# A change to a kernel

A Trainium2 kernel in raw Bass. Each change is traced through the code before it is run; then its result is given, and at the end why.

## The inputs

From the reference program:

~~~python
D_MODEL = 1024
BATCH = 1
SEQ = 512
DEPTH = 2
N_MIXERS = 2
MEM_LEN = 256
EPS = 1e-6
HG_HEADS = 8
HG_DIM = D_MODEL // HG_HEADS
HG_WIDTH = HG_HEADS * HG_DIM
HG_CHUNK = 64
GM_CHUNK = 128
GM_GROUPS = 8
GM_WIDTH = 2 * D_MODEL
GM_GROUP_DIM = GM_WIDTH // GM_GROUPS
XA_HEADS = 4
XA_DIM = D_MODEL // XA_HEADS
XA_WIDTH = XA_HEADS * XA_DIM
D_FF = 2816
N_HGRN = (DEPTH + 1) // 2
N_GMLP = DEPTH // 2
HG_IN = 4 * HG_WIDTH + XA_WIDTH
GM_IN = 2 * GM_WIDTH + XA_WIDTH
kernel_name = "hybrid_hgrn2_gmlp_memory_macaron"
_drawn_inputs = setup_inputs
def setup_inputs(seed: int = 0) -> dict:
    key = jax.random.key(seed)
    ks = iter(jax.random.split(key, 32))
    def nrm(shape, scale):
        return jax.random.normal(next(ks), shape, jnp.float32) * scale
    def gain(shape):
        return 1.0 + nrm(shape, 0.05)
    return {
        "x": nrm((BATCH, SEQ, D_MODEL), 1.0),
        "mem": nrm((BATCH, MEM_LEN, D_MODEL), 1.0),
        "mem_norm": gain((D_MODEL,)),
        "lb_logits": nrm((DEPTH + 1, HG_WIDTH), 0.1),
        "ffn1_norm": gain((DEPTH, D_MODEL)),
        "ffn1_w_in": nrm((DEPTH, D_MODEL, 2 * D_FF), D_MODEL ** -0.5),
        "ffn1_w_out": nrm((DEPTH, D_FF, D_MODEL), D_FF ** -0.5),
        "mix_norm": gain((DEPTH, D_MODEL)),
        "mem_w_kv": nrm((DEPTH, D_MODEL, 2 * XA_WIDTH), D_MODEL ** -0.5),
        "hgrn_w_in": nrm((N_HGRN, D_MODEL, HG_IN), D_MODEL ** -0.5),
        "hgrn_gnorm": gain((N_HGRN, HG_DIM)),
        "hgrn_w_out": nrm((N_HGRN, HG_WIDTH + XA_WIDTH, D_MODEL), (HG_WIDTH + XA_WIDTH) ** -0.5),
        "gmlp_w_in": nrm((N_GMLP, D_MODEL, GM_IN), D_MODEL ** -0.5),
        "gmlp_ln_g": gain((N_GMLP, GM_WIDTH)),
        "gmlp_ln_b": nrm((N_GMLP, GM_WIDTH), 0.02),
        "gmlp_w_s": nrm((N_GMLP, GM_GROUPS, GM_CHUNK, GM_CHUNK), GM_CHUNK ** -0.5),
        "gmlp_b_s": 1.0 + nrm((N_GMLP, GM_GROUPS, GM_CHUNK), 0.1),
        "gmlp_w_out": nrm((N_GMLP, GM_WIDTH + XA_WIDTH, D_MODEL), (GM_WIDTH + XA_WIDTH) ** -0.5),
        "ffn2_norm": gain((DEPTH, D_MODEL)),
        "ffn2_w_in": nrm((DEPTH, D_MODEL, 2 * D_FF), D_MODEL ** -0.5),
        "ffn2_w_out": nrm((DEPTH, D_FF, D_MODEL), D_FF ** -0.5),
        "final_norm": gain((D_MODEL,)),
    }
def setup_inputs(seed=0):
    import zlib
    import numpy as np
    out = dict(_drawn_inputs(seed))
    spreads = {}
    factors = {'mem_norm': 8.0,
     'lb_logits': 49.357,
     'gmlp_ln_g': 18.53,
     'gmlp_ln_b': 46.871,
     'hgrn_gnorm': 5.54,
     'gmlp_b_s': 6.622,
     'ffn2_norm': 6.035}
    for name, (base, spread) in spreads.items():
        noise = np.random.default_rng([zlib.crc32(name.encode()), seed]).standard_normal(out[name].shape)
        drawn = base * np.exp(spread * noise) if base else spread * noise
        out[name] = __import__('jax').numpy.asarray(drawn.astype(out[name].dtype))
    for name, factor in factors.items():
        out[name] = (out[name] * factor).astype(out[name].dtype)
    return out
~~~

## The kernel

This version passes the check below. Parts that the changes do not touch are left out, as marked.

~~~python
from contextlib import ExitStack
import numpy as np
import concourse.bass as bass
from concourse import mybir
from concourse.alu_op_type import AluOpType as ALU
F32 = mybir.dt.float32
F32R = mybir.dt.float32r
I32 = mybir.dt.int32
ACT = mybir.ActivationFunctionType
AX_X = mybir.AxisListType.X
P = 128
EPS = 1e-6
D = 1024
DB = D // P
T = 512
MEM = 256
MB = MEM // P
# ... lines 18 to 28 left out
KU = 8
LANES = 4
VECTORS = (("mem_norm", DB), ("ffn1_norm", 2 * DB), ("mix_norm", 2 * DB), ("ffn2_norm", 2 * DB),
           ("final_norm", DB), ("lb_logits", 3 * DB), ("hgrn_gnorm", 1), ("gmlp_ln_g", GB), ("gmlp_ln_b", GB))
ROWS = {}
_at = 0
for _name, _n in VECTORS:
    ROWS[_name] = _at
    _at += _n
NROWS = _at
# ... lines 39 to 50 left out
def hybrid_trunk(nc, a, out):
# ... lines 52 to 59 left out
    def blocks_of(w):
        return w.rearrange("(kb p) c -> p kb c", p=P)
# ... lines 62 to 69 left out
    GAINS = [ROWS["ffn1_norm"], ROWS["mix_norm"], ROWS["ffn2_norm"],
             ROWS["ffn1_norm"] + DB, ROWS["mix_norm"] + DB, ROWS["ffn2_norm"] + DB, ROWS["final_norm"]]
    k_scratch = nc.dram_tensor("k_scratch", (16, P, MEM), F32).ap()
    v_scratch = nc.dram_tensor("v_scratch", (16, P, MEM), F32).ap()
    KV_QUADS = ("k", "k", "v", "v", "k", "k", "v", "v")
    def kv_turn_of(it):
        return KV_QUADS[:it].count(KV_QUADS[it])
    with ExitStack() as ctx:
        def sb(name, shape, dt=F32):
            return ctx.enter_context(nc.sbuf_tensor(name, shape, dt))
        sems = {}
        def sem(name):
            if name not in sems:
                sems[name] = ctx.enter_context(nc.semaphore(name))
            return sems[name]
        x = sb("x", [P, DB, T])
# ... lines 86 to 89 left out
        ident = sb("ident", [P, P])
        ones = sb("ones", [P, P])
        vecs = sb("vecs", [P, NROWS])
# ... lines 93 to 97 left out
        q_row = sb("q_row", [P, P])
        small = sb("small", [P, 96])
        with nc.sbuf_tensor("h_hi", [P, DB, T], F32R) as h_hi, nc.sbuf_tensor("h_lo", [P, DB, T], F32R) as h_lo:
            pass
        out_rows = sb("out_rows", [P, 2 * DB, T])[:, 0:DB, :].rearrange("p b t -> p (b t)").rearrange(
            "p (tb c) -> p tb c", tb=TB)
        with nc.sbuf_tensor("act_hi", [P, 24, T], F32R) as act_hi, nc.sbuf_tensor("act_lo", [P, 24, T], F32R) as act_lo:
            pass
        work = sb("work", [P, 48, T])
        acc = [ctx.enter_context(nc.psum_tensor(f"acc{i}", [P, T], F32)) for i in range(LANES)]
        mix = [ctx.enter_context(nc.psum_tensor(f"mix{i}", [P, T], F32)) for i in range(4)]
        sq_sum, sq_one = sq[:, 0, :], sq[:, 1, :]
# ... lines 110 to 116 stand in the diff
        def f32(ap):
            return ap.bitcast(F32)
        def loop(eng, lo, hi, body):
            if hi - lo == 1:
                body(lo)
            else:
                with eng.Fori(lo, hi) as it:
                    body(it)
        def stand_alone(eng):
            eng.sem_inc(sem("wait_passed"), 1)
        def ahead(q, j):
            return (q, j + 2) if j + 2 < LANES else (q + 1, j - 2)
# ... lines 129 to 141 left out
        class Attention:
            def __init__(self, layer, phase, kv_at, tmp_at):
                self.layer, self.ph = layer, phase
                self.kT = work[:, kv_at:kv_at + 4, :].rearrange("p b (k m) -> p (b k) m", k=2)
                self.v = work[:, kv_at + 4:kv_at + 8, :].rearrange("p h (mb c) -> p h mb c", mb=MB)
                self.qT = work[:, tmp_at:tmp_at + 4, :]
                self.p = work[:, tmp_at + 4:tmp_at + 6, :].rearrange("p b (k m) -> p (b k) m", k=2)
                self.pT = work[:, tmp_at + 6:tmp_at + 8, :]
            def load(self, pool):
# ... lines 151 to 154 left out
                b = DB * self.layer
                pool.dma_start(self.kT, k_scratch[b:b + DB].rearrange("b p m -> p b m")).then_inc(sem("kv_loaded"), 16)
                pool.dma_start(self.v.rearrange("p h mb c -> p (h mb) c"),
                               v_scratch[b:b + DB].rearrange("b p c -> p b c")).then_inc(sem("kv_loaded"), 16)
            def tensor(self, pe, s):
                if s % 2 == 0 and 0 <= (s - 4) // 2 < XH and s >= 4:
# ... lines 161 to 163 left out
                    for dv in range(2):
                        for mb in range(MB):
                            m = pe.matmul(mix[2 + dv][:], self.v[:, h, mb, dv * P:(dv + 1) * P], self.pT[:, mb, :],
                                          start=(mb == 0), stop=(mb == MB - 1))
                    m.then_inc(sem("pv_done"), 1)
                if s % 2 == 0 and s >= 2 and (s - 2) // 2 < XH:
# ... lines 170 to 176 left out
                    for tb in range(TB):
                        for d in range(2):
                            m = pe.matmul(mix[tb // 2][:, (tb % 2) * MEM:(tb % 2 + 1) * MEM],
# ... lines 180 to 182 left out
                if s % 2 == 1 and s >= 3 and (s - 3) // 2 < XH:
# ... lines 184 to 188 left out
                    for mb in range(MB):
                        for tb in range(TB):
                            m = pe.transpose(mix[2 + mb][:, tb * P:(tb + 1) * P],
                                             self.p[:, tb, mb * P:(mb + 1) * P], ident[:])
                    m.then_inc(sem("p_turned"), 1)
            def vector(self, dve, s):
                if 1 <= s <= 2 * XH:
# ... lines 196 to 199 left out
                    dve.tensor_tensor(self.qT[:, u % 4, :], acc[u % LANES][:], rstd[:], ALU.mult).then_inc(acc_read, 1)
                if s % 2 == 1 and s >= 3 and (s - 3) // 2 < XH:
# ... lines 202 to 204 left out
                    for b in range(2):
                        dve.tensor_reduce(mx[:, 2 * b:2 * b + 2], mix[b][:].rearrange("p (k m) -> p k m", k=2), AX_X,
                                          ALU.max).then_inc(sem("max_done"), 1)
                    dve.wait_ge(sem("max_done"), 2 * (n + 1))
                    dve.tensor_scalar(neg, mx, -XSCALE, None, ALU.mult).then_inc(sem("neg_max_ready"), 1)
                if s % 2 == 1 and s >= 5 and (s - 5) // 2 < XH:
                    h = (s - 5) // 2
                    n = XH * self.layer + h
                    for dv in range(2):
                        b = 16 + 2 * h + dv
                        dve.wait_ge(sem("o_mem_hi"), 2 * n + dv + 1)
                        dve.tensor_tensor(act_lo[:, b, :], mix[2 + dv][:], f32(act_hi[:, b, :]),
                                          ALU.subtract).then_inc(sem("o_mem_lo"), 1)
                if s % 2 == 1 and s >= 3 and (s - 3) // 2 < XH:
# ... lines 219 to 222 left out
                    for tb in range(TB):
                        dve.tensor_scalar(self.p[:, tb, :], self.p[:, tb, :], inv[:, tb:tb + 1], None,
                                          ALU.mult).then_inc(sem("p_ready"), 1)
            def scalar(self, act, s):
                if s % 2 == 1 and s >= 5 and (s - 5) // 2 < XH:
# ... lines 228 to 230 left out
                    for dv in range(2):
                        act.activation(act_hi[:, 16 + 2 * h + dv, :], mix[2 + dv][:],
                                       ACT.Copy).then_inc(sem("o_mem_hi"), 1)
# ... lines 234 to 243 left out
                if s % 2 == 0 and s >= 4 and (s - 4) // 2 < XH:
# ... lines 245 to 249 left out
                    for mb in range(MB):
                        act.activation(self.pT[:, mb, :], mix[2 + mb][:], ACT.Copy).then_inc(sem("pT_ready"), 1)
        class Hgrn:
# ... lines 253 to 263 left out
            def tensor(self, pe, h, j, finish):
# ... lines 265 to 307 left out
                if j == 3:
                    pe.wait_ge(sem("o_squared"), n + 1)
                    pe.matmul(mix[2][:], ones[:], tmp[:, 4, :], start=True, stop=True).then_inc(sem("oss_done"), 1)
            def unit_of(self, h, j):
                return LANES * (self.ph.q0 + 2 + h) + j
            def vector(self, dve, h, j, own, mixer, finish):
                n = h - 1
                if j == 0:
                    if mixer:
                        dve.wait_ge(sem("khat_ready"), n + 1)
                        dve.wait_ge(unit_done, self.unit_of(h, 0))
                        dve.tensor_tensor(tmp[:, 2, :], acc[3][:], rstd[:], ALU.mult).then_inc(acc_read, 1)
                    if finish:
                        dve.wait_ge(sem("o_rstd"), n)
                        dve.scalar_tensor_tensor(tmp[:, 5, :], mix[1][:], vecs[:, ROWS["hgrn_gnorm"]:ROWS["hgrn_gnorm"] + 1],
                                                 tmp[:, 5, :], ALU.mult, ALU.mult).then_inc(sem("o_scaled"), 1)
                    if own:
# ... lines 325 to 327 left out
                        dve.tensor_tensor(tmp[:, 0, :], acc[0][:], rstd[:], ALU.mult).then_inc(acc_read, 1)
                    if mixer:
# ... lines 330 to 333 left out
                        dve.copy_predicated(self.a_m, self.mask, mix[2][:]).then_inc(sem("a_masked"), 1)
                    if finish:
                        dve.wait_ge(sem("o_hi"), n)
                        dve.tensor_tensor(act_lo[:, h - 2, :], tmp[:, 4, :], f32(act_hi[:, h - 2, :]),
                                          ALU.subtract).then_inc(sem("o_lo"), 1)
                if j == 2:
                    if own:
# ... lines 341 to 343 left out
                        dve.tensor_tensor(tmp[:, 2, :], acc[1][:], rstd[:], ALU.mult).then_inc(acc_read, 1)
                    if mixer:
                        dve.wait_ge(sem("kv_done"), n + 1)
                        for c in range(NCH - 1):
# ... lines 348 to 351 left out
                            else:
                                dve.wait_ge(sem("state_done"), (NCH - 1) * n + c)
                                dve.scalar_tensor_tensor(dst, self.state[:, P * (c - 1):P * c], self.decay[:, c:c + 1],
                                                         kv_c, ALU.mult, ALU.add).then_inc(sem("state_done"), 1)
# ... lines 356 to 362 left out
                if j == 3 and own:
                    dve.wait_ge(unit_done, self.unit_of(h, 3))
                    dve.tensor_tensor(self.vT, acc[2][:], rstd[:], ALU.mult).then_inc(acc_read, 1)
# ... lines 366 to 370 left out
                    dve.tensor_tensor(tmp[:, 2, :].rearrange("p (c t) -> p c t", t=CHUNK),
                                      b3[:, :, CHUNK - 1:CHUNK].to_broadcast([P, NCH, CHUNK]), b3,
                                      ALU.subtract).then_inc(sem("rest_ready"), 1)
# ... lines 374 to 379 left out
            def scalar(self, act, h, j, own, mixer, finish):
                n = h - 1
                g_at = self.ph.g0 + 2 * XH + LANES * h
                if j == 0:
                    if finish:
                        act.wait_ge(sem("oss_done"), n)
                        act.activation(tmp[:, 5, :], mix[2][:], ACT.Ln, bias=small[:, 40:41],
                                       scale=1.0 / P).then_inc(sem("o_log"), 1)
                        act.wait_ge(sem("o_log"), n)
                        act.activation(tmp[:, 5, :], tmp[:, 5, :], ACT.Exp, scale=-0.5).then_inc(sem("o_rstd"), 1)
                    if mixer:
                        act.wait_ge(acc_read, g_at)
                        act.activation(tmp[:, 3, :], tmp[:, 2, :], ACT.Exp, scale=-1.0).then_inc(sem("g_exp"), 1)
                        act.wait_ge(sem("g_exp"), n + 1)
                        act.activation(tmp[:, 3, :], tmp[:, 3, :], ACT.Identity, bias=ones[:, 0:1]).then_inc(sem("g_den"), 1)
                    if own:
                        act.wait_ge(acc_read, g_at + 1)
                        act.activation(tmp[:, 1, :], tmp[:, 0, :], ACT.Exp, scale=-1.0).then_inc(sem("q_exp"), 1)
                        act.wait_ge(sem("q_exp"), h + 1)
                        act.activation(tmp[:, 1, :], tmp[:, 1, :], ACT.Identity, bias=ones[:, 0:1]).then_inc(sem("q_den"), 1)
                    if mixer:
                        act.wait_ge(sem("v_turned"), n + 1)
                        act.activation(self.v_t, mix[3][:], ACT.Copy).then_inc(sem("v_t_ready"), 1)
                        act.wait_ge(sem("khat_turned"), n + 1)
                        act.activation(self.khat_t, mix[0][:], ACT.Copy).then_inc(sem("khat_t_ready"), 1)
                    if finish:
                        act.wait_ge(sem("o_gated"), n)
                        act.activation(act_hi[:, h - 2, :], tmp[:, 4, :], ACT.Copy).then_inc(sem("o_hi"), 1)
                if j == 2 and own:
                    act.wait_ge(acc_read, g_at + 2)
                    act.activation(tmp[:, 3, :], tmp[:, 2, :], ACT.Exp, scale=-1.0).then_inc(sem("f_exp"), 1)
# ... lines 411 to 414 left out
                if j == 3:
                    if mixer:
# ... lines 417 to 419 left out
                        act.activation(tmp[:, 4, :], mix[1][:], ACT.Square).then_inc(sem("o_squared"), 1)
                    if own:
                        act.wait_ge(sem("b_ready"), h + 1)
                        act.activation(self.eb, self.b, ACT.Exp).then_inc(sem("eb_ready"), 1)
                        act.activation(self.enb, self.b, ACT.Exp, scale=-1.0).then_inc(sem("enb_ready"), 1)
                        act.wait_ge(sem("rest_ready"), h + 1)
                        act.activation(tmp[:, 2, :], tmp[:, 2, :], ACT.Exp).then_inc(sem("rest_exp"), 1)
            def pool(self, pool, h, j, own, mixer, finish):
                n = h - 1
                if j == 0:
                    if finish:
                        pool.wait_ge(sem("g_ready"), n)
                        pool.wait_ge(sem("o_scaled"), n)
                        pool.tensor_tensor(tmp[:, 4, :], tmp[:, 5, :], self.sg, ALU.mult).then_inc(sem("o_gated"), 1)
                    if mixer:
# ... lines 435 to 437 left out
                        pool.tensor_tensor(self.sg, tmp[:, 2, :], tmp[:, 3, :], ALU.mult).then_inc(sem("g_ready"), 1)
                if j == 2 and own:
                    pool.wait_ge(sem("f_ready"), h + 1)
                    stand_alone(pool)
                    pool.tensor_scalar(self.k, tmp[:, 3, :], -1.0, 1.0, ALU.mult, ALU.add).then_inc(sem("k_ready"), 1)
                if j == 3 and own:
# ... lines 444 to 447 left out
                    pool.tensor_tensor(self.kinv, self.k, self.enb, ALU.mult).then_inc(sem("qdec_ready"), 1)
                    pool.wait_ge(sem("rest_exp"), h + 1)
                    pool.tensor_tensor(self.khat, self.k, tmp[:, 2, :], ALU.mult).then_inc(sem("khat_ready"), 1)
                    pool.wait_ge(sem("q_sig"), h + 1)
                    pool.tensor_tensor(self.q, tmp[:, 0, :], tmp[:, 1, :], ALU.mult).then_inc(sem("q_ready"), 1)
                    pool.wait_ge(sem("q_ready"), h + 1)
                    pool.tensor_tensor(self.qdec, self.q, self.eb, ALU.mult).then_inc(sem("qdec_ready"), 1)
        class Gmlp:
# ... lines 456 to 483 left out
            def setup_vector(self, dve, s):
                if s == 2:
                    dve.wait_ge(sem("ws_turned"), 1)
                    for b in range(2):
                        dve.tensor_copy(pair[:, b, :], mix[b][:]).then_inc(sem("wt_ready"), 1)
                if s == 3:
                    dve.wait_ge(sem("row_sums_done"), 1)
                    for b in range(2):
                        dve.tensor_copy(sq[:, b, :], mix[2 + b][:]).then_inc(sem("row_sums_ready"), 1)
# ... lines 493 to 503 left out
            def v_vector(self, dve, it, j, first=False):
                c = LANES * it + j
                if not (first and j == 0):
# ... lines 507 to 510 left out
                    dve.tensor_tensor(tmp[:, b, :], acc[(j - 1) % LANES][:], rstd[:], ALU.mult).then_inc(acc_read, 1)
# ... lines 512 to 526 left out
            def v_scalar(self, act, it, j, first=False):
                c = LANES * it + j
                if not (first and j < 2):
                    act.wait_ge(sem("v_blk_turned"), c - 1)
                    act.activation(work[:, c - 2, :], mix[(j - 2) % 2][:], ACT.Copy).then_inc(sem("v_stored"), 1)
# ... lines 532 to 535 left out
            def u_vector(self, dve, it, j):
# ... lines 537 to 542 left out
                dve.tensor_tensor(tmp[:, j % 2, :], acc[j][:], rstd[:], ALU.mult).then_inc(acc_read, 1)
            def u_scalar(self, act, it, j):
                c = LANES * it + j
                act.wait_ge(acc_read, self.ph.g0 + 2 * XH + GB + c + 1)
                act.activation(work[:, 24 + c, :], tmp[:, j % 2, :], ACT.Gelu).then_inc(sem("u_ready"), 1)
            def norm_vector(self, dve, bt, j):
# ... lines 549 to 553 left out
                for n in range(TB):
                    dve.tensor_scalar(tmp[:, 2 + j % 2, P * n:P * (n + 1)], work[:, m, P * n:P * (n + 1)],
                                      self.mean_var[:, n, 0:1], self.v_rstd[:, n:n + 1], ALU.subtract,
                                      ALU.mult).then_inc(sem("v_normed"), 1)
# ... lines 558 to 566 left out
            def mix_vector(self, dve, bt, j):
# ... lines 568 to 572 left out
                dve.scalar_tensor_tensor(q_row[:], self.row_sums[:, g, :], vecs[:, bass.ds(ROWS["gmlp_ln_b"] + m, 1)],
                                         bs_all[:, g, :], ALU.mult, ALU.add).then_inc(sem("q_row_ready"), 1)
# ... lines 575 to 577 left out
                dve.scalar_tensor_tensor(t.rearrange("p (n t) -> p n t", n=TB),
# ... lines 579 to 581 left out
                                         ALU.mult, ALU.add).then_inc(sem("mixed_ready"), 1)
            def rest_vector(self, dve, bt, j):
                m, t = LANES * bt + j, tmp[:, 4 + j % 2, :]
                dve.wait_ge(sem("mix_hi"), m + 1)
                dve.tensor_tensor(act_lo[:, m, :], t, f32(act_hi[:, m, :]), ALU.subtract).then_inc(sem("mix_lo"), 1)
            def mix_pool(self, pool, bt, j):
# ... lines 588 to 591 left out
                pool.tensor_tensor(t, t, work[:, 24 + m, :], ALU.mult).then_inc(sem("mix_prod"), 1)
            def mix_scalar(self, act, bt, j):
                m = LANES * bt + j
                act.wait_ge(sem("mix_prod"), m + 1)
                act.activation(act_hi[:, m, :], tmp[:, 4 + j % 2, :], ACT.Copy).then_inc(sem("mix_hi"), 1)
        v_stats_sb = sb("v_stats_sb", [P, TB, 4, 6])
        in_phases = [i for i, (kind, _) in enumerate(phases) if kind.endswith("_in")]
# ... lines 599 to 606 left out
        def _(sp):
            for mb in range(MB):
                sp.dma_start(mem_raw[:, mb, :], a["mem"][0, mb * P:(mb + 1) * P, :]).then_inc(sem(f"mem_loaded{mb}"), 16)
# ... lines 610 to 616 left out
            for it, kind in enumerate(KV_QUADS):
                w, turn = kv_w[it // 4], kv_turn_of(it) % 2
                for j in range(LANES):
# ... lines 620 to 623 left out
                    else:
# ... lines 625 to 627 left out
                        sp.dma_start(raw[:, j].rearrange("p (k z) c -> p k (z c)", z=2),
                                     w[:, 4 * kh:4 * kh + 4, DB * P + MEM * head:DB * P + MEM * (head + 1)]
                                     ).then_inc(w_loaded[j], 16)
            n_ffn = 0
            for kind, ph in phases:
# ... lines 633 to 638 left out
                elif kind == "hgrn_in":
                    w = hgrn_w[0]
                    def body(it):
                        for j in range(LANES):
                            load(ph.q0 + it, j, w[:, :, cols(4 * DB + LANES * it + j)])
                    loop(sp, 0, 2, body)
                    def body(h):
                        for j in range(LANES):
                            load(ph.q0 + 2 + h, j, w[:, :, cols(DB * j + h)])
# ... lines 648 to 655 left out
                else:
                    w = (ffn_w[n_ffn] if kind == "ffn_out" else hgrn_w if kind == "hgrn_out" else gmlp_w)[1]
                    rows = OUT_ROWS[kind]
                    def body(it):
                        for r, (w0, _, nkb) in enumerate(rows):
                            for g in range(LANES):
                                load(ph.q0 + len(rows) * it + r, g, w[:, w0:w0 + nkb, cols(LANES * it + g)], nkb)
                    loop(sp, 0, 2, body)
                    n_ffn += kind == "ffn_out"
            out_v = out[0].rearrange("(tb p) c -> p tb c", p=P)
            for tb in range(TB):
                sp.wait_ge(sem("rows_by_vector" if tb % 2 == 0 else "rows_by_scalar"), tb // 2 + 1)
                sp.dma_start(out_v[:, tb, :], out_rows[:, tb, :]).then_inc(sem("stored"), 16)
            sp.wait_ge(sem("stored"), 16 * TB)
# ... lines 670 to 675 stand in the diff
                    m = pe.transpose(mix[kb // 2][:, (kb % 2) * MEM + mb * P:(kb % 2) * MEM + (mb + 1) * P],
                                     mem_raw[:, mb, kb * P:(kb + 1) * P], ident[:])
                    if mb == MB - 1 and kb % 2:
# ... lines 679 to 684 stand in the diff
                    pe.matmul(acc[3][:, mb * P:(mb + 1) * P], tmp[:, 5, mb * P:(mb + 1) * P], ident[:], start=True,
                              stop=True)
                pe.wait_ge(sem("rows_loaded"), 16 * (len(VECTORS) - 1))
                pe.transpose(acc[3][:, MEM:MEM + NROWS], vec_rows[0:NROWS, :],
                             ident[0:NROWS, 0:NROWS]).then_inc(sem("vecs_turned"), 1)
            def turn_x(u):
                if u == 0:
                    pe.wait_ge(sem("x_loaded"), 16)
                if u >= 2:
                    pe.wait_ge(sem("x_ready"), u - 1)
                for tb in range(TB):
                    m = pe.transpose(mix[2 + u % 2][:, tb * P:(tb + 1) * P], x_raw[:, tb, u * P:(u + 1) * P], ident[:])
                m.then_inc(sem("x_turned"), 1)
            def unit(q, j, operands, bank, start, stop, each=None):
                pe.wait_ge(w_lo_ready, LANES * q + j + 1)
                last = len(operands) - 1
                for i, (hi, lo) in enumerate(operands):
                    if each:
                        each(i)
                    pe.matmul(bank, w_hi[:, j, i, :], hi, start=(start and i == 0), stop=False)
                    pe.matmul(bank, w_hi[:, j, i, :], lo, start=False, stop=False)
                    m = pe.matmul(bank, w_lo[:, j, i, :], hi, start=False, stop=(stop and i == last))
# ... lines 707 to 713 stand in the diff
                    if first and j == 2:
                        pe.wait_ge(sem("vecs_ready"), 1)
                    if first and j == 3:
                        pe.wait_ge(sem("vecs_ready"), 2)
                    if not first:
                        if KV_QUADS[it - 1] == "k":
                            pe.wait_ge(acc_read, LANES * turn + j - 3)
                        else:
                            pe.wait_ge(sem("v_staged"), LANES * kv_turn_of(it - 1) + j + 1)
                    unit(it, j, mem_parts, acc[j][:, 0:MEM], True, True, mem_block if first and j == 0 else None)
                    if first and j == 1:
# ... lines 725 to 727 left out
            def v_quad(it):
                for j in range(LANES):
# ... lines 730 to 738 left out
                    for kk in range(4):
                        k = 4 * kh + kk
                        for mb in range(MB):
                            bank, toks = acc[2 * p + mb][:, 0:MEM], slice(mb * P, (mb + 1) * P)
                            pe.matmul(bank, mem_hi[:, k, toks], top[:, kk, :], start=(k == 0), stop=False)
                            pe.matmul(bank, mem_hi[:, k, toks], rest[:, kk, :], start=False, stop=False)
                            m = pe.matmul(bank, mem_lo[:, k, toks], top[:, kk, :], start=False, stop=(k == DB - 1))
# ... lines 746 to 748 left out
            h_parts = [(h_hi[:, k, :], h_lo[:, k, :]) for k in range(DB)]
            def in_unit(ph, s, it, j, first=False):
                def each(i):
                    pe.wait_ge(h_lo_ready, DB * s + i + 1)
# ... lines 753 to 755 left out
                unit(ph.q0 + it, j, h_parts, acc[j][:], True, True, each if first and j == 0 else None)
                if first and j == 0:
                    pe.wait_ge(sq_sum_ready, DB * (s + 1))
                    pe.matmul(mix[3][:], ones[:], sq_sum, start=True, stop=True).then_inc(ss_done, 1)
            s = n_ffn = 0
            for i, (kind, ph) in enumerate(phases):
# ... lines 762 to 801 left out
                else:
                    rows = OUT_ROWS[kind]
                    def body(it, beside=None):
                        for r, (_, a0, nkb) in enumerate(rows):
                            parts = [(act_hi[:, a0 + k, :], act_lo[:, a0 + k, :]) for k in range(nkb)]
                            for g in range(LANES):
# ... lines 808 to 818 left out
                                unit(ph.q0 + len(rows) * it + r, g, parts, acc[g][:], r == 0, r == len(rows) - 1,
# ... lines 820 to 824 left out
                    def turn_out(it, g):
                        for gg in ([g - 1] if g else []) + ([g] if g == LANES - 1 else []):
                            m_ = LANES * it + gg
                            pe.wait_ge(xg_ready, DB * s + m_ + 1)
                            for tb in range(TB):
                                m = pe.transpose(mix[gg][:, tb * P:(tb + 1) * P], tmp[:, 4 + gg % 2, tb * P:(tb + 1) * P],
                                                 ident[:])
# ... lines 832 to 848 left out
                        n_ffn += 1
                    continue
            pe.wait_ge(sq_sum_ready, DB * (s + 1))
            pe.wait_ge(acc_read, Phase.group)
            for tb in range(TB):
                m = pe.matmul(acc[0][:, tb:tb + 1], sq_sum[:, tb * P:(tb + 1) * P], ones[:, 0:1], start=True, stop=True)
            m.then_inc(ss_done, 1)
        @block.vector
        def _(dve):
            def lo(q, j, nkb=KU):
                dve.wait_ge(w_hi_ready, LANES * q + j + 1)
                dve.tensor_tensor(w_lo[:, j, 0:nkb], raw[:, j, 0:nkb], f32(w_hi[:, j, 0:nkb]), ALU.subtract).then_inc(w_lo_ready, 1)
# ... lines 861 to 881 stand in the diff
            dve.tensor_scalar(mss, mss, 1.0 / D, EPS, ALU.mult, ALU.add).then_inc(sem("mem_var"), 1)
            dve.wait_ge(sem("mem_std"), 1)
            dve.reciprocal(mss, mss).then_inc(sem("mem_rstd"), 1)
            dve.wait_ge(sem("mem_rstd"), 1)
            for mb in range(MB):
                dve.tensor_scalar(tmp[:, 5, mb * P:(mb + 1) * P], ones[:], mss[:, mb:mb + 1], None,
                                  ALU.mult).then_inc(sem("mem_rstd_wide"), 1)
            lo(0, 2)
            dve.wait_ge(sem("vecs_turned"), 2)
            dve.tensor_copy(rstd[:, 0:MEM], acc[3][:, 0:MEM]).then_inc(sem("mem_rstd_ready"), 1)
            dve.tensor_copy(vecs[:], acc[3][:, MEM:MEM + NROWS]).then_inc(sem("vecs_ready"), 1)
            dve.wait_ge(sem("mem_rstd_ready"), 1)
            def take_x(u):
                dve.wait_ge(sem("x_turned"), u + 1)
                dve.tensor_copy(x[:, u, :], mix[2 + u % 2][:]).then_inc(sem("x_ready"), 1)
            def lower_bounds():
                lg = [vecs[:, ROWS["lb_logits"] + DB * i:ROWS["lb_logits"] + DB * (i + 1)] for i in range(3)]
# ... lines 899 to 903 left out
                for i in range(3):
                    dve.tensor_tensor(e[i], lg[i], top, ALU.subtract).then_inc(sem("lb_shifted"), 1)
# ... lines 906 to 912 left out
                dve.tensor_tensor(small[:, 24:32], e[0], top, ALU.mult).then_inc(sem("lb_step"), 1)
                dve.wait_ge(sem("lb_step"), 6)
                dve.tensor_scalar(small[:, 32:40], small[:, 24:32], -1.0, 1.0, ALU.mult, ALU.add).then_inc(sem("lb_step"), 1)
                dve.wait_ge(sem("lb_step"), 7)
            def gained(s, m_, t):
                g = GAINS[s] + m_
                dve.tensor_scalar(t, x[:, m_, :], vecs[:, bass.ds(g, 1)], None, ALU.mult).then_inc(xg_ready, 1)
            def h_rest(s, m_, t):
                dve.wait_ge(h_hi_ready, DB * s + m_ + 1)
                dve.tensor_tensor(h_lo[:, m_, :], t, f32(h_hi[:, m_, :]), ALU.subtract).then_inc(h_lo_ready, 1)
            def kv_quad(it):
                first, turn = it == 0, kv_turn_of(it)
                def take(j):
                    if KV_QUADS[it] == "k":
# ... lines 927 to 929 left out
                        dve.tensor_tensor(tmp[:, j, 0:MEM], acc[j][:, 0:MEM], rstd[:, 0:MEM], ALU.mult).then_inc(acc_read, 1)
                    if it < 2:
                        take_x(LANES * it + j)
                for j in range(LANES):
                    if first and j == 1:
                        lo(0, 3)
# ... lines 936 to 944 left out
                    if not (first and j < 2):
                        lo(*ahead(it, j))
# ... lines 947 to 951 left out
            def norm_stats(s):
                dve.wait_ge(ss_done, s + 1)
                dve.tensor_scalar(rstd[:], mix[3][:], 1.0 / D, EPS, ALU.mult, ALU.add).then_inc(var_ready, 1)
# ... lines 955 to 958 left out
            for i, (kind, ph) in enumerate(phases):
                if kind == "ffn_in":
# ... lines 961 to 964 left out
                    def body(it, first=False):
                        f0 = FB * n_ffn + 2 * it
                        def gate(j):
                            dve.wait_ge(unit_done, LANES * (ph.q0 + it) + j + 1)
                            dve.tensor_tensor(tmp[:, j, :], acc[j][:], rstd[:], ALU.mult).then_inc(acc_read, 1)
                        def up(j):
# ... lines 971 to 973 left out
                            dve.tensor_tensor(tmp[:, j, :], tmp[:, j, :], tmp[:, j - 1, :], ALU.mult).then_inc(prod_done, 1)
                        def rest(j):
                            f = 2 * it + j // 2
                            dve.wait_ge(act_hi_ready, f0 + j // 2 + 1)
                            dve.tensor_tensor(act_lo[:, f, :], tmp[:, j, :], f32(act_hi[:, f, :]),
                                              ALU.subtract).then_inc(act_lo_ready, 1)
# ... lines 980 to 1008 left out
                elif kind == "gmlp_in":
# ... lines 1010 to 1033 left out
                    def u_body(it, first=False):
                        for j in range(LANES):
# ... lines 1036 to 1042 left out
                            lo(*ahead(ph.q0 + 6 + it, j))
# ... lines 1044 to 1049 left out
                else:
                    rows = OUT_ROWS[kind]
                    nr = len(rows)
                    scale = 0.5 if kind == "ffn_out" else 1.0
                    s += 1
                    final = s == len(in_phases)
                    def body(it, beside=None, last=False):
                        def take(g):
                            m_, t = LANES * it + g, tmp[:, 4 + g % 2, :]
                            dve.wait_ge(unit_done, LANES * (ph.q0 + nr * it + nr - 1) + g + 1)
                            dve.scalar_tensor_tensor(x[:, m_, :], acc[g][:], scale, x[:, m_, :], ALU.mult,
# ... lines 1061 to 1067 left out
                        for r in range(nr):
                            for g in range(LANES):
# ... lines 1070 to 1073 left out
                                if not (last and r == nr - 1 and g >= 2):
                                    lo(*ahead(ph.q0 + nr * it + r, g), blocks_ahead(kind, r, g))
# ... lines 1076 to 1108 left out
            dve.tensor_scalar(fin, acc[0][:, 0:TB], 1.0 / D, EPS, ALU.mult, ALU.add).then_inc(var_ready, 1)
            dve.wait_ge(std_ready, s + 1)
            dve.reciprocal(fin, fin).then_inc(rstd_ready, 1)
            dve.wait_ge(rstd_ready, s + 1)
            dve.wait_ge(sem("out_staged"), DB)
            for tb in (0, 2):
                dve.tensor_scalar(out_rows[:, tb, :], out_rows[:, tb, :], fin[:, tb:tb + 1], None,
                                  ALU.mult).then_inc(sem("rows_by_vector"), 1)
        @block.scalar
        def _(act):
            act.dma_start(vec_rows[0:DB, :], a["mem_norm"].rearrange("(r c) -> r c", c=P)).then_inc(sem("gain_loaded"), 16)
            act.preload_act_table(ACT.Sqrt)
            def hi(q, j, nkb=KU):
# ... lines 1122 to 1131 stand in the diff
                act.activation(mem_junk, mem_raw[:, mb, :], ACT.Square,
                               accum_out=small[:, 60 + mb:61 + mb]).then_inc(sem("mem_squared"), 1)
                act.wait_ge(sem("mem_squared"), mb + 1)
            act.wait_ge(sem("mem_var"), 1)
            act.activation(small[:, 60:62], small[:, 60:62], ACT.Sqrt).then_inc(sem("mem_std"), 1)
            def h_top(s, m_, t):
                act.wait_ge(xg_ready, DB * s + m_ + 1)
                act.activation(h_hi[:, m_, :], t, ACT.Copy).then_inc(h_hi_ready, 1)
            def take_v(it, p):
                turn = kv_turn_of(it)
                act.wait_ge(unit_done, LANES * it + 2 * p + 2)
                for mb in range(MB):
                    at = 2 * p + mb
                    if turn:
                        act.wait_ge(sem(f"mv_stored{at}"), 16 * turn)
                    act.activation(tmp[:, at, MEM:2 * MEM], acc[at][:, 0:MEM], ACT.Copy,
                                   scale=small[:, 60 + mb:61 + mb]).then_inc(sem("v_staged"), 1)
# ... lines 1149 to 1169 left out
            for i, (kind, ph) in enumerate(phases):
                if kind == "ffn_in":
                    def body(it, first=False):
# ... lines 1173 to 1176 left out
                        def top(j):
                            act.wait_ge(prod_done, f0 + j // 2 + 1)
                            act.activation(act_hi[:, 2 * it + j // 2, :], tmp[:, j, :], ACT.Copy).then_inc(act_hi_ready, 1)
# ... lines 1180 to 1207 left out
                elif kind == "gmlp_in":
# ... lines 1209 to 1221 left out
                    for j in range(LANES):
                        if j == 0:
                            gm.v_scalar(act, 4, 0)
                        else:
                            if j == 1:
                                act.wait_ge(sem("v_blk_turned"), GB)
                                act.activation(work[:, GB - 1, :], mix[1][:], ACT.Copy).then_inc(sem("v_stored"), 1)
# ... lines 1229 to 1246 left out
                else:
# ... lines 1248 to 1250 left out
                    def body(it, beside=None, last=False):
                        def take(g):
# ... lines 1253 to 1255 left out
                            else:
                                act.wait_ge(sem("out_turned"), m_ + 1)
                                act.activation(out_rows[:, :, m_ * P:(m_ + 1) * P],
                                               mix[g][:].rearrange("p (tb c) -> p tb c", tb=TB),
                                               ACT.Copy).then_inc(sem("out_staged"), 1)
# ... lines 1261 to 1302 left out
            for tb in (1, 3):
                act.activation(out_rows[:, tb, :], out_rows[:, tb, :], ACT.Copy,
                               scale=fin[:, tb:tb + 1]).then_inc(sem("rows_by_scalar"), 1)
        @block.gpsimd
        def _(pool):
            pool.memset(ident[:], 0.0).then_inc(sem("consts"), 1)
# ... lines 1309 to 1332 left out
            def squares(s, m_, source, count):
                pool.wait_ge(source, count)
                if not (type(m_) is int and m_ == 0 and s == 0):
                    pool.wait_ge(sq_sum_ready, DB * s + m_)
                pool.tensor_tensor(sq_one, x[:, m_, :], x[:, m_, :], ALU.mult).then_inc(sq_ready, 1)
                pool.wait_ge(sq_ready, DB * s + m_ + 1)
                pool.tensor_tensor(sq_sum, sq_sum, sq_one, ALU.add).then_inc(sq_sum_ready, 1)
            def store_k(it, j):
# ... lines 1341 to 1343 left out
                pool.dma_start(k_scratch[n], tmp[:, j, 0:MEM]).then_inc(sem(f"k_stored{j}"), 16)
            def store_v(it, j):
# ... lines 1346 to 1348 left out
                pool.dma_start(v_scratch[n], tmp[:, j, MEM:2 * MEM]).then_inc(sem(f"mv_stored{j}"), 16)
# ... lines 1350 to 1413 left out
~~~

## The check

Each version is built for the chip and then run in the instruction-level simulator with its race detector on. The run must end, and the outputs must be finite and agree with the reference within bounds. A version can fail by a data race, a semaphore race, a deadlock, NaN or inf, wrong values, a read of memory that it has not written, or a refusal by the build. The simulator fills memory that was never written with NaN and refuses most reads of bytes that still belong to an earlier tile. The race detector takes semaphore waits and drains, with what follows from them, as order. Queue order serves between TensorE's matmuls and transposes, except in the row-tile case below; on another engine it does not order a compute instruction's write after an earlier compute instruction's read, whatever the distance. It also counts as data races, when nothing orders them, two engines on one PSUM bank and 32-partition quadrant, reads included; two matmuls from different row tiles of one tiling mode into one bank and quadrant; and two Pool instructions in which different Q7 cores both read or both write the same 16 partitions, the cores being counted from each operand's start partition. A wait on an engine's compute instruction covers its earlier compute instructions. Most reads of SBUF or PSUM bytes last written under another tensor's name are refused, padding included.

## Change 1, to the kernel above

~~~diff
--- before.py
+++ after.py
@@ -110,7 +110,6 @@
         mem_hi = act_hi[:, 0:4, :].rearrange("p b (k m) -> p (b k) m", k=2)
         mem_lo = act_lo[:, 0:4, :].rearrange("p b (k m) -> p (b k) m", k=2)
         mem_raw = work[:, 40:44, :].rearrange("p b t -> p (b t)").rearrange("p (mb c) -> p mb c", mb=MB)
-        mem_g = work[:, 44:48, :].rearrange("p b (k m) -> p (b k) m", k=2)
         mem_junk = work[:, 36:38, :].rearrange("p b t -> p (b t)")
         x_raw = work[:, 16:24, :].rearrange("p b t -> p (b t)").rearrange("p (tb c) -> p tb c", tb=TB)
         vec_rows = work[:, 38, 0:P]
@@ -670,6 +669,10 @@
         @block.tensor
         def _(pe):
             pe.wait_ge(sem("consts"), 4)
+            def keep_busy(count):
+                for _ in range(count):
+                    pe.matmul(acc[1][:, MEM:MEM + P], ident[:], ident[:], start=True, stop=True)
+            keep_busy(7)
             for mb in range(MB):
                 pe.wait_ge(sem(f"mem_loaded{mb}"), 16)
                 for kb in range(DB):
@@ -679,6 +682,7 @@
                         m.then_inc(sem("mem_turned"), 1)
             pe.wait_ge(sem("gain_loaded"), 16)
             pe.transpose(acc[2][:, 0:DB], vec_rows[0:DB, :], ident[0:DB, 0:DB]).then_inc(sem("vecs_turned"), 1)
+            keep_busy(8)
             def turn_vectors():
                 pe.wait_ge(sem("mem_rstd_wide"), MB)
                 for mb in range(MB):
@@ -707,7 +711,7 @@
                 m.then_inc(unit_done, 1)
             mem_parts = [(mem_hi[:, k, :], mem_lo[:, k, :]) for k in range(DB)]
             def mem_block(k):
-                pe.wait_ge(sem("mem_lo_ready"), k // 2 + 1)
+                pe.wait_ge(sem("mem_lo_ready"), k + 1)
             def k_quad(it):
                 turn, first = kv_turn_of(it), it == 0
                 for j in range(LANES):
@@ -861,21 +865,13 @@
             dve.wait_ge(sem("vecs_turned"), 1)
             dve.tensor_copy(vecs[:, 0:DB], acc[2][:, 0:DB]).then_inc(sem("vecs_ready"), 1)
             dve.wait_ge(sem("vecs_ready"), 1)
-            def mem_rest(n):
-                pr = slice(2 * n, 2 * n + 2)
-                dve.wait_ge(sem("mem_hi_ready"), n + 1)
-                dve.tensor_tensor(mem_lo[:, pr, :], mem_g[:, pr, :], f32(mem_hi[:, pr, :]),
-                                  ALU.subtract).then_inc(sem("mem_lo_ready"), 1)
+            lo(0, 0)
             for kb in range(DB):
-                dve.wait_ge(sem("mem_turned"), kb // 2 + 1)
                 g = ROWS["mem_norm"] + kb
-                dve.tensor_scalar(mem_g[:, kb, :], mix[kb // 2][:, (kb % 2) * MEM:(kb % 2 + 1) * MEM], vecs[:, g:g + 1],
-                                  None, ALU.mult).then_inc(sem("mem_gained"), 1)
-                if kb == 3:
-                    lo(0, 0)
-                    mem_rest(0)
-            for n in range(1, DB // 2):
-                mem_rest(n)
+                dve.wait_ge(sem("mem_hi_ready"), kb + 1)
+                dve.scalar_tensor_tensor(mem_lo[:, kb, :], mix[kb // 2][:, (kb % 2) * MEM:(kb % 2 + 1) * MEM],
+                                         vecs[:, g:g + 1], f32(mem_hi[:, kb, :]), ALU.mult,
+                                         ALU.subtract).then_inc(sem("mem_lo_ready"), 1)
             lo(0, 1)
             mss = small[:, 60:62]
             dve.wait_ge(sem("mem_squared"), MB)
@@ -1122,10 +1118,12 @@
                 act.wait_ge(w_loaded[j], 16 * (q + 1))
                 act.activation(w_hi[:, j, 0:nkb], raw[:, j, 0:nkb], ACT.Copy).then_inc(w_hi_ready, 1)
             hi(0, 0)
-            for n in range(DB // 2):
-                pr = slice(2 * n, 2 * n + 2)
-                act.wait_ge(sem("mem_gained"), 2 * n + 2)
-                act.activation(mem_hi[:, pr, :], mem_g[:, pr, :], ACT.Copy).then_inc(sem("mem_hi_ready"), 1)
+            act.wait_ge(sem("vecs_ready"), 1)
+            for kb in range(DB):
+                g = ROWS["mem_norm"] + kb
+                act.wait_ge(sem("mem_turned"), kb // 2 + 1)
+                act.activation(mem_hi[:, kb, :], mix[kb // 2][:, (kb % 2) * MEM:(kb % 2 + 1) * MEM], ACT.Copy,
+                               scale=vecs[:, g:g + 1]).then_inc(sem("mem_hi_ready"), 1)
             hi(0, 1)
             for mb in range(MB):
                 act.wait_ge(sem(f"mem_loaded{mb}"), 16)
~~~

### Trace

1. The hunks, in order.
 - Hunk 1 deletes the buffer name `mem_g` (`work[:, 44:48, :]`).
 - Hunk 2 adds `keep_busy`, matmuls of `ident` by `ident` into `acc[1]` columns 256..383, and runs seven before the memory transposes.
 - Hunk 3 runs eight more after the transpose into `acc[2]`.
 - Hunk 4 makes `mem_block(k)` wait for `mem_lo_ready` at k+1 instead of k//2+1.
 - Hunk 5 (Vector) moves `lo(0, 0)` to the front. It replaces the gained copy and paired subtraction by eight `scalar_tensor_tensor` that read `mix[kb // 2]`, `vecs` and `mem_hi`, write `mem_lo` and increment `mem_lo_ready`. The waits on `mem_turned` and the increments of `mem_gained` go.
 - Hunk 6 (Scalar) waits for `vecs_ready` at 1. Then it runs eight Copy activations from `mix[kb // 2]`, scaled by `vecs[:, g:g + 1]`, into `mem_hi[:, kb, :]`, each incrementing `mem_hi_ready`.

2. `mem_g`. Every printed read and write of it is removed: the `tensor_scalar` write, the `tensor_tensor` read in `mem_rest`, and the activation read. Lines are left out elsewhere, but no printed line still uses the name. `mem_junk`, `mem_raw` and `vec_rows` sit at other block numbers of `work` (36..37, 40..43, 38). Nothing is newly read there.

3. `keep_busy`. Is its output legal, and does it disturb a partial sum? Columns MEM to MEM+P are 256..383 of a 512-column fp32 bank, so one bank is used. `start=True` clears the bits of all of `acc[1]`. The first real user of that bank is `unit(0, 1, ...)` in `k_quad(0)`, whose first matmul has start set itself and which comes later on the PE queue. The Trainium skill's PSUM page says matmuls start and complete in program order, so the PE writes land in order. No printed line reads columns 256..383 of `acc[1]` at this stage, and Vector's read of `acc[1]` waits on `unit_done`. The operand `ident` is covered by `pe.wait_ge(sem("consts"), 4)`, the same wait that covers the transposes after it.

4. Can the eight later copies collide with Vector's read of `acc[2][:, 0:DB]`? They write `acc[1]`, another bank. The K=8 transpose goes to `acc[2]` as well, so no two row tiles share a bank here. Closed by the bank index.

5. Semaphore counts on `mem_lo_ready`. There were four increments, one per pair; now there are eight, one per kb. `mem_block(k)` waits for k+1: k=0 needs 1, k=3 needs 4, k=7 needs 8, all reachable. The wait also carries `mem_hi`, since each subtraction first waits for `mem_hi_ready` at kb+1. Any other user of this semaphore would lie in lines left out; no guess is made.

6. Is there a cycle? Vector copies `acc[2]` into `vecs[:, 0:DB]`, increments `vecs_ready`, waits for it, then runs `lo(0, 0)`, which waits for `w_hi_ready` at 1. Scalar's `hi(0, 0)` precedes its new wait on `vecs_ready`, so it runs on the loaded weights alone. Scalar then needs `vecs_ready` at 1, already incremented by Vector before `lo(0, 0)`. After that Scalar waits only on `mem_turned` for kb//2+1 (1, 1, 2, 2, 3, 3, 4, 4), supplied by PE at odd kb of the second mb. Vector waits on Scalar, and Scalar does not wait on Vector inside the loop. No cycle appears.

7. Does dropping Vector's own `mem_turned` wait leave its `mix` read uncovered from PE's transposes? Vector at kb waits for `mem_hi_ready` at kb+1, whose Scalar increment followed Scalar's wait for `mem_turned` at kb//2+1. That chain orders the transposes into the bank before the Vector read. At kb=0 the chain is `mem_turned` 1, then `mem_hi_ready` 1. At kb=7 it is 4, then 8. Covered.

8. Operands. `scalar_tensor_tensor` takes one tensor from PSUM (`mix`) and one from SBUF (`f32(mem_hi)`), with a [P, 1] SBUF scalar. The Trainium skill's PSUM page allows a VectorE instruction at most one tensor input from PSUM, which holds here. A Copy activation with a [P, 1] scale is the form already used in `take_v`. Gain times the turned block, less its rounded top, gives the same split as before, apart from rounding.

9. The new pattern has two engines reading one `mix` bank. Bank `mix[0]` holds kb=0 in columns 0..255 and kb=1 in columns 256..511, since the slice is `(kb % 2) * MEM`. Before, Vector alone read these banks in this stage and Scalar read the SBUF copy `mem_g`. Now both do. Is each pair of reads ordered?

10. First trips. Scalar at kb=0 waits for `mem_turned` at 1, reads `mix[0]` columns 0..255 on 128 partitions, and increments `mem_hi_ready` to 1. Scalar at kb=1 waits for `mem_turned` at kb//2+1 = 1, already met, and reads `mix[0]` columns 256..511. Vector at kb=0 waits for `mem_hi_ready` at 1, then reads `mix[0]` columns 0..255. Vector kb=0 is thus ordered after Scalar kb=0 only. Scalar kb=1 does not wait for Vector kb=0, because the only signal of that instruction is `mem_lo_ready`, on which the printed Scalar loop never waits. Nor does Vector kb=0 wait for `mem_hi_ready` at 2. The two reads of `mix[0]` are unordered.

11. Could something else separate them? `lo(0, 0)` in front of Vector's loop may delay Vector in time, but it waits only for `w_hi_ready` at 1, which Scalar raises before the whole loop. It gives no order with Scalar kb=1. Disjoint columns do not help either: the PSUM page says that accesses by two engines to the same bank and 32-partition quadrant collide, Scalar read with Vector read included. All four quadrants are in common.

12. Middle and last trips. At kb=4, Vector waits for `mem_hi_ready` at 5 and reads `mix[2]`, while Scalar kb=5 reads `mix[2]` having waited only for `mem_turned` at 3. At kb=6, Vector waits for 7 and reads `mix[3]`, while Scalar kb=7 reads `mix[3]` after `mem_turned` 4. Odd kb is safe: Vector kb=1 waits for 2, and Scalar kb=2 is in `mix[1]`. So four pairs are open, one per bank. By contrast `Attention` uses `mix[2 + dv]`, one whole bank per step, so Scalar's next read is in another bank.

13. Later reuse of the banks. `mem_block(7)` waits for all eight `mem_lo_ready`, which cover both engines' reads, before PE completes the first unit. The place of the first `turn_x` call is left out, so nothing rests on it.

14. Weighing. Counts, legality and progress hold on the printed lines. The unordered Scalar and Vector reads of one PSUM bank exist in the dependency structure on every schedule, first at `mix[0]` with Scalar kb=1 against Vector kb=0. They arise in the opening stage, before any output exists. The forecast is a data race in the form of a PSUM bank conflict.

Verdict before the run: it fails with a data race (chance of passing: 5 in 100).

### Result

The version failed with a data race.

~~~text
PsumBankConflict: PSUM bank conflict (core 0): DVE READ(mix0) and the earlier Activation READ(mix0) both use PSUM bank 4, partitions 0-31, and nothing orders them: the earlier instruction is Activation instruction #4 and engine DVE is only synchronized with Activation instructions through #3.
Prior Instruction I-10518 : ACT Activation wait:S[mem_turned]>=1 out=[dt.float32r@act_hi_set+256:[[12288, 128], [1, 256]]] in=[dt.float32@mix0_set+256:[[512, 128], [1, 256]], 0, dt.float32@vecs_set+1:[[121, 128], [1, 1]], 0] func=ActivationFunctionType.Copy  update:S[mem_hi_ready]++1
Current Instruction I-7979 : DVE TensorScalarPtr wait:S[mem_hi_ready]>=1 out=[dt.float32r@act_lo_set:[[12288, 128], [1, 256]]] in=[dt.float32@mix0_set:[[512, 128], [1, 256]], dt.float32@vecs_set:[[121, 128], [1, 1]], dt.float32@act_hi_set:[[12288, 128], [1, 256]]] op0=AluOpType.mult reverse0=False op1=AluOpType.subtract reverse1=False apply_transpose=False is_tensor_scalar_addr=False is_scalar_tensor_tensor=True is_tensor_tensor_scan=False negate_second_output=False  update:S[mem_lo_ready]++1
~~~

## Trying a fix

Step 10 found it: Vector at kb=0 waits for `mem_hi_ready` at 1, which is Activation #3, while #4, Scalar kb=1, reads `mix0+256`. A repair can put Vector after both Scalar reads of its bank. Step 12's pairs need a repair too, so Vector's one wait is rounded up to each bank's even count.

~~~diff
--- before.py
+++ after.py
@@ -869,5 +869,5 @@
             for kb in range(DB):
                 g = ROWS["mem_norm"] + kb
-                dve.wait_ge(sem("mem_hi_ready"), kb + 1)
+                dve.wait_ge(sem("mem_hi_ready"), 2 * (kb // 2) + 2)
                 dve.scalar_tensor_tensor(mem_lo[:, kb, :], mix[kb // 2][:, (kb % 2) * MEM:(kb % 2 + 1) * MEM],
                                          vecs[:, g:g + 1], f32(mem_hi[:, kb, :]), ALU.mult,
~~~

Vector now waits for 2, 2, 4, 4, 6, 6, 8, 8, so both Scalar reads of a bank precede its own, and later Scalar reads are in other banks. All eight increments come without Scalar waiting for Vector in the loop, so no cycle arises. The wait at 8 also puts the full copy into `vecs` after Scalar's gain reads. The remaining risk is a fault that this one hid, in left-out lines or the opening `keep_busy` matmuls, and it looks small. Chance of passing: 90 in 100.

The patched version passed the check.

The pass confirms that rounding Vector's wait up to each bank's even count orders all four pairs in the simulator; the patched version was not run on a chip. The patch cures the fault. It gives up the overlap of Vector's even kb with Scalar's next read of that bank, and nothing of the change. Scalar could instead wait at odd kb for `mem_lo_ready` at kb; that form was not run. The `keep_busy` hunks were not tested alone.

## Why change 1 failed

The deciding rule is in the message and the Trainium skill's PSUM page: accesses by two engines to one bank and quadrant must be ordered, reads and disjoint columns included. Before the change Scalar read the SBUF copy `mem_g`, so Vector alone read these banks in that stage.

A chip would be harmed if the reads overlapped: the PSUM page reports `PSUM_COLLISION` and mostly wrong data for colliding reads, measured on trn2. This kernel was not run on a chip.

The trace in hindsight. Step 10 decided it, and step 11 disposed of `lo(0, 0)` and the disjoint columns. The failing run stopped at the first of the four pairs that step 12 counts. The patched version mends all four and keeps `keep_busy`, the eight-step `mem_lo_ready` count and the deletion of `mem_g`, so its pass settles, for the simulator and for these hunks together, the doubts of steps 2 to 6. Steps 2, 5 and 13 noted left-out lines without resting the verdict on them.

To carry over. When a change lets a second engine read a PSUM bank directly instead of an SBUF copy, check every pair of accesses by different engines per bank and quadrant, disjoint columns and read with read included. Where a producer-consumer semaphore runs one way only, look for the producer's next access to the same bank.
